# A change to a kernel

A Trainium2 kernel in Tile for eight cores. Each change is traced through the code before it is run; then its result is given, and at the end why.

## The inputs

From the reference program:

~~~python
D_MODEL = 1024
BATCH = 1
SEQ = 256
DEPTH = 2
GRID_W = 64
CTX_LEN = 256
EPS = 1e-6
ROPE_THETA = 10000.0
ROT_DIM = 32
Q_BLOCK = 128
DA_HEADS = 6
DA_DIM = ROT_DIM
DA_VDIM = 2 * DA_DIM
DA_W = DA_HEADS * DA_VDIM
MLA_HEADS = 6
MLA_Q_RANK = 256
MLA_KV_RANK = 128
MLA_NOPE = 64
MLA_ROPE = ROT_DIM
MLA_VDIM = 64
MLA_W = MLA_HEADS * MLA_VDIM
HG_HEADS = 4
HG_KDIM = 128
HG_VDIM = 64
HG_CHUNK = 64
HG_KW = HG_HEADS * HG_KDIM
HG_VW = HG_HEADS * HG_VDIM
FORGET_FLOOR = 1e-30
D_MIX = DA_W + MLA_W + HG_VW
D_IN = 3 * DA_W + MLA_Q_RANK + MLA_KV_RANK + MLA_ROPE + 3 * HG_KW + 2 * HG_VW
D_FF = 4 * D_MODEL
N_MOD = 6
kernel_name = 'hybrid_parallel_group_dit_block'
_drawn_inputs = setup_float32
def setup_float32(seed: int = 0) -> dict:
    key = jax.random.key(0)
    ks = jax.random.split(key, 24)
    f32 = jnp.float32
    def nrm(k, shape, scale):
        return jax.random.normal(k, shape, f32) * scale
    return {
        'x': nrm(ks[0], (BATCH, SEQ, D_MODEL), 1.0),
        'c': nrm(ks[1], (BATCH, D_MODEL), 1.0),
        'ctx': nrm(ks[2], (BATCH, CTX_LEN, D_MODEL), 1.0),
        'c_ctx': nrm(ks[3], (D_MODEL,), 1.0),
        'w_mod': nrm(ks[4], (DEPTH, D_MODEL, N_MOD * D_MODEL), 0.5 * D_MODEL ** -0.5),
        'b_mod': nrm(ks[5], (DEPTH, N_MOD * D_MODEL), 0.01),
        'g_mix': 1.0 + nrm(ks[6], (DEPTH, D_MODEL), 0.05),
        'g_mlp': 1.0 + nrm(ks[7], (DEPTH, D_MODEL), 0.05),
        'w_in': nrm(ks[8], (DEPTH, D_MODEL, D_IN), D_MODEL ** -0.5),
        'w_out': nrm(ks[9], (DEPTH, D_MIX, D_MODEL), D_MIX ** -0.5),
        'da_lambda': nrm(ks[10], (DEPTH, 4, DA_DIM), 0.1),
        'da_subln_g': 1.0 + nrm(ks[11], (DEPTH, DA_VDIM), 0.05),
        'mla_g_cq': 1.0 + nrm(ks[12], (DEPTH, MLA_Q_RANK), 0.05),
        'mla_g_ckv': 1.0 + nrm(ks[13], (DEPTH, MLA_KV_RANK), 0.05),
        'mla_w_uq': nrm(ks[14], (DEPTH, MLA_Q_RANK, MLA_HEADS * (MLA_NOPE + MLA_ROPE)), MLA_Q_RANK ** -0.5),
        'mla_w_ukv': nrm(ks[15], (DEPTH, MLA_KV_RANK, MLA_HEADS * (MLA_NOPE + MLA_VDIM)), MLA_KV_RANK ** -0.5),
        'hg_lower_bounds': 1.0 + nrm(ks[16], (2, DEPTH, HG_KW), 0.1),
        'hg_norm_g': 1.0 + nrm(ks[17], (DEPTH, HG_VDIM), 0.05),
        'w_ff1': nrm(ks[18], (DEPTH, D_MODEL, D_FF), D_MODEL ** -0.5),
        'w_ff2': nrm(ks[19], (DEPTH, D_FF, D_MODEL), D_FF ** -0.5),
        'g_final': 1.0 + nrm(ks[20], (D_MODEL,), 0.05),
    }
def setup_float32(seed=0):
    import zlib
    import numpy as np
    out = dict(_drawn_inputs(seed))
    spreads = {}
    factors = {'g_mix': 3.174,
     'da_lambda': 5.566,
     'da_subln_g': 5.664,
     'mla_g_cq': 8.0,
     'mla_g_ckv': 8.0,
     'hg_lower_bounds': 8.0,
     'hg_norm_g': 8.0}
    for name, (base, spread) in spreads.items():
        noise = np.random.default_rng([zlib.crc32(name.encode()), seed]).standard_normal(out[name].shape)
        drawn = base * np.exp(spread * noise) if base else spread * noise
        out[name] = jnp.asarray(drawn.astype(out[name].dtype))
    for name, factor in factors.items():
        out[name] = (out[name] * factor).astype(out[name].dtype)
    return out
def setup_inputs():
    return {k: jnp.asarray(v).astype(jnp.bfloat16) for k, v in setup_float32(0).items()}
~~~

## The kernel

This version passes the check below. Parts that the changes do not touch are left out, as marked.

~~~python
import math
import numpy as np
import ml_dtypes
from concourse import mybir, bass
AF = mybir.ActivationFunctionType
ALU = mybir.AluOpType
AX = mybir.AxisListType
BF = mybir.dt.bfloat16
HF = mybir.dt.float16
F32 = mybir.dt.float32
ALL = ("core_a", "core_b", "hbm")
GROUPS = [list(range(8))]
EPS = 1e-6
T = 32
LNF = math.log(1e-30)
LV = (1, 2, 4, 8, 16, 32, 64)
def input_shard_spec():
    return {
        "w_mod": (None, None, ALL),
        "b_mod": (None, ALL),
        "w_ff1": (None, None, ALL),
        "w_ff2": (None, ALL, None),
    }
def _const_tables():
    cols = {}
    parts = []
    n = 0
    def add(name, a):
        nonlocal n
        cols[name] = (n, n + a.shape[1])
        parts.append(a.astype(np.float32))
        n += a.shape[1]
    add("ident", np.eye(128))
    blk = np.zeros((128, 128))
    blk[:64, :64] = 1
    blk[64:, 64:] = 1
    add("blk64", blk)
    rot32 = np.zeros((32, 32))
    for d in range(32):
        if (d % 16) < 8:
            rot32[d + 8, d] = -1.0
        else:
            rot32[d - 8, d] = 1.0
    for nm, base in (("q", 0), ("k", 64)):
        sel = np.zeros((128, 128))
        rot = np.zeros((128, 128))
        for c in range(2):
            for d in range(32):
                sel[base + 32 * c + d, 64 * c + d] = 1.0
            rot[base + 32 * c: base + 32 * c + 32, 64 * c: 64 * c + 32] = rot32
        add("sel" + nm, sel)
        add("rot" + nm, rot)
    r = np.zeros((128, 32))
    r[:32] = rot32
    add("rot32", r)
    s = np.arange(128)[:, None]
    for B in LV:
        j = np.arange(64)[None, :]
        b, i = j // B, j % B
        same = (s // (2 * B)) == b
        up = (s % (2 * B)) >= B
        add("m%d" % B, (same & ~up).astype(np.float32))
    add("flip", np.eye(128)[::-1])
    return np.concatenate(parts, axis=1).astype(np.float16), cols
def _rope_tables():
    tok = np.arange(256)
    inv = (10000.0 ** (-np.arange(8, dtype=np.float32) / 8)).astype(np.float32)
    row = (tok // 64).astype(np.float32)
    col = (tok % 64).astype(np.float32)
    p = np.arange(128) % 32
    ax, f = p // 16, p % 8
    pos = np.where(ax[:, None] == 0, row[None, :], col[None, :]).astype(np.float32)
    ang = pos * inv[f][:, None]
    return np.concatenate([np.cos(ang), np.sin(ang)], axis=1).astype(np.float32)
def kernel(tc, ins, outs):
    nc = tc.nc
    from contextlib import ExitStack
    es = ExitStack()
    with es:
        W = es.enter_context(tc.sbuf_pool(name="w", bufs=1))
        WK = es.enter_context(tc.sbuf_pool(name="wk", bufs=2))
        PS = es.enter_context(tc.psum_pool(name="ps", bufs=3))
        PSH = es.enter_context(tc.psum_pool(name="psh", bufs=2))
        PSA = es.enter_context(tc.psum_pool(name="psa", bufs=1))
        K(nc, tc, ins, outs, W, WK, PS, PSH, PSA).run()
class K:
    def __init__(self, nc, tc, ins, outs, W, WK, PS, PSH, PSA):
        self.nc, self.tc, self.ins, self.out = nc, tc, ins, outs[0]
        self.W, self.WK, self.PS, self.PSH, self.PSA = W, WK, PS, PSH, PSA
    def mm(self, out, lhsT, rhs, start=False, stop=True):
        self.nc.tensor.matmul(out, lhsT=lhsT, rhs=rhs, start=start, stop=stop, skip_group_check=True)
    def zero(self, ps, n, p0=0, p1=128):
        self.mm(ps, self.zeros[:, 0:p1 - p0], self.zeros[:, 0:n], start=True)
    def ps(self, dt=F32, n=512):
        return self.PS.tile([128, n], dt, name="mm", tag="mm")
    def acc(self, kind):
        return self.PSA.tile([128, 512], F32, name="acc" + kind, tag="acc" + kind)
    def wk(self, shape, dt, name, bufs=None):
        return self.WK.tile(shape, dt, name=name, tag=name, **({"bufs": bufs} if bufs else {}))
    def bcast(self, dst, src, pattern_in, pattern_out, stream=None, kind="repeat"):
        with self.tc.collective(replica_groups=GROUPS, shared_outs=[dst], sems=1, stream=stream) as cc:
            inc = cc.remote_dma_broadcast_einops(dst, src, remote_sem=cc.sems[0], **{kind: pattern_in + " -> " + pattern_out})
            cc.wait_inc(cc.sems[0], inc, acquire=[dst])
    def ld(self, out, src, ax=None, n=1):
        if n == 1:
            return self.nc.sync.dma_start(out=out, in_=src)
        w = out.shape[ax] // n
        for i in range(n):
            c = (slice(None),) * ax + (slice(i * w, (i + 1) * w),)
            self.nc.sync.dma_start(out=out[c], in_=src[c])
    def load_first(self):
        nc, W, ins = self.nc, self.W, self.ins
        self.pid = pid = nc.sync.partition_id()
        tab, self.cc = _const_tables()
        self.cin = W.tile([128, 8, 2], BF, name="cin")
        self.ld(self.cin[:, :, 0], ins["c_ctx"].rearrange("(p k) -> p k", p=128))
        self.ld(self.cin[:, :, 1], ins["c"][0].rearrange("(p k) -> p k", p=128))
        self.wmod, self.bmod, self.wl = [None, None], [None, None], [None, None]
        self.load_mod(0)
        self.xo = W.tile([64, 1024], BF, name="xo")
        self.ld(self.xo[0:32, :], ins["ctx"][0, bass.ds(pid * 32, 32), :])
        self.ld(self.xo[32:64, :], ins["x"][0, bass.ds(pid * 32, 32), :])
        self.ctab = W.tile([128, tab.shape[1]], HF, name="ctab")
        self.ld(self.ctab[:], nc.inline_tensor(tab, name="ctab_d")[:])
        gm = self.gm = W.tile([128, 5, 8], BF, name="gm")
        for l in range(2):
            self.ld(gm[:, l, :], ins["g_mix"][l].rearrange("(k p) -> p k", p=128))
            self.ld(gm[:, 2 + l, :], ins["g_mlp"][l].rearrange("(k p) -> p k", p=128))
        self.ld(gm[:, 4, :], ins["g_final"].rearrange("(k p) -> p k", p=128))
        self.load_layer_a(0)
    def load_mod(self, l):
        v = self.ins["w_mod"][l].rearrange("(p k) c -> p k c", p=128)
        self.wmod[l] = self.WK.tile([128, 8, 768], BF, name=f"wmod{l}", tag="wmod", bufs=1)
        self.ld(self.wmod[l], v, 1, 8)
        self.bmod[l] = self.W.tile([128, 6], BF, name=f"bmod{l}")
        self.ld(self.bmod[l][:], self.ins["b_mod"][l].rearrange("(i p) -> p i", p=128))
    def load_layer_a(self, l):
        nc, W, ins, pid = self.nc, self.W, self.ins, self.pid
        d = self.wl[l] = {}
        v = ins["w_in"][l].rearrange("(k p) c -> p k c", p=128)
        def tl(name, shape, dt=BF):
            d[name] = W.tile(shape, dt, name=f"{name}{l}")
            return d[name]
        wlat = tl("wlat", [128, 8, 416])
        self.ld(wlat, v[:, :, 1152:1568], 1, 8)
        wA = tl("wA", [128, 8, 128])
        self.ld(wA[:, :, 0:64], v[:, :, bass.ds(pid * 64, 64)])
        self.ld(wA[:, :, 64:128], v[:, :, bass.ds(pid * 64 + 384, 64)])
        wV = tl("wV", [128, 8, 128])
        self.ld(wV[:, :, 0:64], v[:, :, bass.ds(pid * 64 + 768, 64)])
        self.ld(wV[:, :, 64:128], v[:, :, bass.ds((pid // 2) * 64 + 3104, 64)])
        wZ = tl("wZ", [128, 8, 128])
        self.ld(wZ[:, :, 0:64], v[:, :, bass.ds(pid * 64 + 2080, 64)])
        self.ld(wZ[:, :, 64:128], v[:, :, bass.ds(pid * 64 + 2592, 64)])
        wQ = tl("wQ", [128, 8, 64])
        self.ld(wQ[:], v[:, :, bass.ds(pid * 64 + 1568, 64)])
        if l == 0:
            rt = nc.inline_tensor(_rope_tables(), name="rope_d")
            self.rope = W.tile([128, 512], F32, name="rope")
            self.ld(self.rope[:], rt[:])
            self.ropeo = W.tile([32, 2, T], F32, name="ropeo")
            self.ld(self.ropeo[:, 0, :], rt[0:32, bass.ds(pid * 32, 32)])
            self.ld(self.ropeo[:, 1, :], rt[0:32, bass.ds(pid * 32 + 256, 32)])
        sv = tl("sv", [128, 8])
        self.ld(sv[:, 0:2], ins["mla_g_cq"][l].rearrange("(k p) -> p k", p=128))
        self.ld(sv[:, 2:3], ins["mla_g_ckv"][l].rearrange("(k p) -> p k", p=128))
        if l:
            for dr in range(2):
                self.ld(sv[64 * dr:64 * dr + 64, 3:5], ins["hg_lower_bounds"][dr, :, bass.ds(pid * 64, 64)].rearrange("y p -> p y"))
        for h in range(2):
            self.ld(sv[64 * h:64 * h + 64, 5:6], ins["da_subln_g"][l].rearrange("(p o) -> p o", o=1))
        self.ld(sv[64:128, 6:7], ins["hg_norm_g"][l].rearrange("(p o) -> p o", o=1))
        wuq = tl("wuq", [128, 2, 576])
        self.ld(wuq[:], ins["mla_w_uq"][l].rearrange("(k p) c -> p k c", p=128))
        wukv = tl("wukv", [128, 768])
        self.ld(wukv[:], ins["mla_w_ukv"][l])
        lamr = tl("lamr", [128, 128])
        self.ld(lamr[:], ins["da_lambda"][l].rearrange("a b -> (a b)").partition_broadcast(128))
        wgate = tl("wgate", [128, 8, 256])
        self.ld(wgate, v[:, :, 3360:3616], 1, 2)
    def load_layer_b(self, l):
        ins = self.ins
        d = self.wl[l]
        wo = d["wo"] = self.WK.tile([128, 8, 1024], BF, name=f"wo{l}", tag="wo", bufs=1)
        src = ins["w_out"][l]
        for i in range(2):
            c = slice(512 * i, 512 * i + 512)
            self.ld(wo[0:64, 0:4, c], src[0:256, c].rearrange("(j p) c -> p j c", p=64), 1, 2)
            self.ld(wo[64:128, 0:4, c], src[768:1024, c].rearrange("(j p) c -> p j c", p=64), 1, 2)
            self.ld(wo[:, 4:8, c], src[256:768, c].rearrange("(j p) c -> p j c", p=128), 1, 4)
        w1 = d["w1"] = self.WK.tile([128, 8, 512], BF, name=f"w1{l}", tag="w1", bufs=1)
        self.ld(w1, ins["w_ff1"][l].rearrange("(k p) c -> p k c", p=128), 1, 8)
        w2 = d["w2"] = self.WK.tile([128, 4, 1024], BF, name=f"w2{l}", tag="w2", bufs=1)
        for i in range(2):
            c = slice(512 * i, 512 * i + 512)
            self.ld(w2[:, :, c], ins["w_ff2"][l].rearrange("(k p) c -> p k c", p=128)[:, :, c], 1, 4)
    def gate_loads(self, src):
        t = self.wk([1, 16], src.dtype, "junk", bufs=4)
        return self.nc.sync.dma_start(out=t[:], in_=src)
    def setup(self):
        nc, W = self.nc, self.W
        nc.scalar.preload_act_table_set("natural_log_exp_and_others")
        self.zeros = W.tile([128, 512], BF, name="zeros")
        nc.vector.memset(self.zeros[:], 0.0)
        self.ones = W.tile([128, 128], BF, name="ones")
        nc.vector.memset(self.ones[:], 1.0)
        self.epsb = W.tile([128, 1], F32, name="epsb")
        nc.vector.memset(self.epsb[:], EPS)
        self.epsy = W.tile([128, 1], F32, name="epsy")
        nc.vector.memset(self.epsy[:], EPS / 4096)
        self.zb = W.tile([128, 1], F32, name="zb")
        nc.vector.memset(self.zb[:], 0.0)
        self.onerow = W.tile([128, 1], F32, name="onerow")
        nc.vector.memset(self.onerow[:], 0.0)
        nc.vector.memset(self.onerow[32:33, :], 64.0)
        nc.vector.memset(self.onerow[96:97, :], 64.0)
        self.load_first()
        self.identb = W.tile([128, 128], BF, name="identb")
        self.ident = self.ctab[:, self.cc["ident"][0]:self.cc["ident"][1]]
        nc.vector.tensor_copy(self.identb[:], self.ident)
        e = self.wk([128, 16], F32, "ce")
        cin = self.cin[:].rearrange("p k g -> p (k g)")
        nc.scalar.activation(e[:], cin, AF.Exp, scale=-1.0)
        nc.vector.tensor_scalar(e[:], e[:], 1.0, None, ALU.add)
        nc.vector.reciprocal(e[:], e[:])
        self.sc = W.tile([128, 8, 2], HF, name="sc")
        nc.vector.tensor_tensor(self.sc[:].rearrange("p k g -> p (k g)"), e[:], cin, ALU.mult)
        self.xT = [W.tile([128, 8, T], F32, name=f"xT{g}") for g in range(2)]
        pt = self.ps(BF, 1024)
        for k in range(8):
            nc.tensor.transpose(pt[:, k * 64:(k + 1) * 64], self.xo[0:64, k * 128:(k + 1) * 128], self.identb[0:64, 0:64])
        for g in range(2):
            nc.vector.tensor_copy(self.xT[g][:], pt[:, 0:512].rearrange("p (k g t) -> p g k t", k=8, g=2)[:, g])
    def tab(self, name):
        a, b = self.cc[name]
        return self.ctab[:, a:b]
    def mods(self, l):
        nc, W = self.nc, self.W
        ps = self.ps()
        for i in range(6):
            for k in range(8):
                self.mm(ps[:, 2 * i:2 * i + 2], self.wmod[l][:, k, i * 128:(i + 1) * 128], self.sc[:, k, :], start=(k == 0))
        own = W.tile([128, 6, 2], F32, name=f"modown{l}")
        nc.vector.tensor_tensor(own[:], ps[:, 0:12].rearrange("p (i g) -> p i g", g=2),
                                self.bmod[l][:].unsqueeze(2).to_broadcast([128, 6, 2]), ALU.add)
        m = W.tile([128, 8, 12], F32, name=f"mod{l}")
        self.bcast(m[:], own[:].rearrange("p i g -> p (i g)"), "R p c", "S p R c", stream="m")
        yield 4.5
        mv = m[:].rearrange("p r c -> p (r c)").rearrange("p (j k g) -> p j k g", j=6, g=2)
        A = W.tile([128, 2, 8, 2], F32, name=f"modA{l}")
        for u, (jj, gi) in enumerate(((1, l), (4, 2 + l))):
            nc.vector.scalar_tensor_tensor(A[:, u], mv[:, jj], 1.0, self.gm[:, gi, :].unsqueeze(2).to_broadcast([128, 8, 2]),
                                           ALU.add, ALU.mult)
        self.mod[l] = mv
        self.modA[l] = A
        yield 0.3
        yield ("set", f"mod{l}")
    def layer_prep(self, l):
        nc, W = self.nc, self.W
        d = self.wl[l]
        li = 0.8 - 0.6 * math.exp(-0.3 * l)
        t = self.wk([128, 2, 32], F32, "lamt")
        lv = d["lamr"][:].rearrange("p (a b c) -> p a b c", a=2, b=2)
        nc.vector.tensor_tensor(t[:], lv[:, :, 0, :], lv[:, :, 1, :], ALU.mult)
        s = self.wk([128, 2], F32, "lams")
        nc.vector.tensor_reduce(s[:], t[:], AX.X, ALU.add)
        nc.scalar.activation(s[:], s[:], AF.Exp)
        nl = d["nlam"] = W.tile([128, 1], F32, name=f"nlam{l}")
        nc.vector.scalar_tensor_tensor(nl[:], s[:, 1:2], -li, s[:, 0:1], ALU.add, ALU.subtract)
        lb = d["lb"] = W.tile([128, 2], F32, name=f"lb{l}")
        if l == 0:
            nc.vector.memset(lb[:, 0:1], 0.0)
        else:
            nc.vector.tensor_tensor(lb[:, 1:2], d["sv"][:, 3:4], d["sv"][:, 4:5], ALU.subtract)
            nc.scalar.activation(lb[:, 1:2], lb[:, 1:2], AF.Exp)
            nc.vector.tensor_scalar(lb[:, 1:2], lb[:, 1:2], 1.0, None, ALU.add)
            nc.vector.reciprocal(lb[:, 0:1], lb[:, 1:2])
        nc.vector.tensor_scalar(lb[:, 1:2], lb[:, 0:1], -1.0, 1.0, ALU.mult, ALU.add)
        gv = d["gv"] = self.W.tile([128, 3], F32, name=f"gv{l}")
        nc.vector.tensor_scalar(gv[:, 0:1], d["sv"][:, 5:6], 1.0 - li, None, ALU.mult)
        nc.vector.tensor_copy(gv[0:64, 1:2], gv[0:64, 0:1])
        nc.vector.tensor_copy(gv[64:128, 1:2], d["sv"][64:128, 6:7])
        gf = d["gf"] = W.tile([128, 3], F32, name=f"gf{l}")
        nc.vector.tensor_copy(gf[:], d["sv"][:, 0:3])
        pt = self.ps(BF, 1024)
        for h in range(6):
            nc.tensor.transpose(pt[0:64, h * 128:(h + 1) * 128], d["wukv"][:, h * 128:h * 128 + 64], self.identb[:])
        wk = d["wukT"] = W.tile([64, 6, 128], BF, name=f"wukT{l}")
        nc.vector.tensor_copy(wk[:].rearrange("p h c -> p (h c)"), pt[0:64, 0:768])
    def norm(self, l, g, u):
        nc = self.nc
        x = self.xT[g]
        A, B = (lambda: self.modA[l][:, u, :, g].unsqueeze(2).to_broadcast([128, 8, T]),
                lambda: self.mod[l][:, 3 * u, :, g].unsqueeze(2).to_broadcast([128, 8, T]))
        early = l == 0 and u == 0
        sq = self.wk([128, 8, T], BF, "nsq")
        nc.scalar.activation(sq[:], x[:], AF.Square)
        xa = self.wk([128, 8, T], F32, "nxa")
        if not early:
            nc.vector.tensor_tensor(xa[:], x[:], A(), ALU.mult)
        yield 0.5
        ps = self.ps()
        for k in range(8):
            self.mm(ps[:, 0:T], self.ones[:], sq[:, k, :], start=(k == 0))
        r = self.rstd(ps[:, 0:T], 1.0 / 1024, [128, T], "nr")
        yield 1.1
        rb = r[:].unsqueeze(1).to_broadcast([128, 8, T])
        nc.vector.tensor_tensor(xa[:], x[:] if early else xa[:], rb, ALU.mult)
        if early:
            yield ("wait", f"mod{l}")
            nc.vector.tensor_tensor(xa[:], xa[:], A(), ALU.mult)
        h = self.W.tile([128, 8, T], BF if u else HF, name=f"h{l}{g}{u}")
        nc.vector.tensor_tensor(h[:], xa[:], B(), ALU.add)
        yield 0.8
        return h
    def recip(self, out, src):
        self.nc.scalar.activation(out, src, AF.Ln)
        self.nc.scalar.activation(out, out, AF.Exp, scale=-1.0)
    def rstd(self, src, scale, shape, name, eps=None):
        nc = self.nc
        r = self.wk(shape, F32, name)
        p = shape[0]
        nc.scalar.activation(r[:], src, AF.Ln, bias=(eps or self.epsb)[0:p, :], scale=scale)
        nc.scalar.activation(r[:], r[:], AF.Exp, scale=-0.5)
        return r
    def latents(self, l, g, h, need_q):
        nc, d = self.nc, self.wl[l]
        ps = self.ps()
        pl = ps[:].rearrange("p (c t) -> p c t", t=T)
        for c in range(4):
            if c < 2 and not need_q:
                continue
            lo, hi = (128 * c, 128 * c + 128) if c < 3 else (384, 416)
            for k in range(8):
                self.mm(pl[0:hi - lo, c, :], d["wlat"][:, k, lo:hi], h[:, k, :], start=(k == 0))
        c0 = 0 if need_q else 2
        sq = self.wk([128, 3, T], BF, "lsq")
        if need_q:
            nc.scalar.activation(sq[:, 0:2, :], pl[:, 0:2, :], AF.Square, scale=1.0 / 16)
        nc.scalar.activation(sq[:, 2, :], pl[:, 2, :], AF.Square, scale=128 ** -0.5)
        yield 1.8
        p2 = self.ps()
        for c in range(c0, 3):
            self.mm(p2[:, (c // 2) * T:(c // 2 + 1) * T], self.ones[:], sq[:, c, :], start=(c in (c0, 2)))
        s0 = (c0 // 2) * T
        r = self.rstd(p2[:, s0:2 * T], 1.0, [128, 2 * T - s0], f"lr{need_q}")
        yield 0.8
        lat = self.W.tile([128, 2, T], HF, name=f"lat{l}{g}")
        nc.vector.memset(lat[:, 1, :], 0.0)
        nc.vector.memset(lat[32:33, 1, :], 64.0)
        nc.vector.scalar_tensor_tensor(lat[:, 0, :], pl[:, 2, :], d["gf"][:, 2:3], r[:, T - s0:2 * T - s0], ALU.mult, ALU.mult)
        if g == 0:
            nc.scalar.copy(lat[0:32, 1, :], pl[0:32, 3, :])
        else:
            self.rope_small(lat[0:32, 1, :], pl[0:32, 3, :], 1)
        latg = self.W.tile([128, 2, 8, T], HF, name=f"latg{l}{g}")
        self.bcast(latg[:], lat[:], "R p a t", "S p a R t", stream=f"l{g}")
        yield ("spawn", self.ckt_of(l, g, latg))
        yield 0.6
        if need_q:
            yield from self.queries(l, g, pl, r)
    def ckt_of(self, l, g, latg):
        nc = self.nc
        yield 3.0
        ckt = self.W.tile([128, 2, 128], HF, name=f"ckt{l}{g}")
        pt = self.ps(HF, 1024)
        for j in range(2):
            nc.tensor.transpose(pt[:, j * 128:(j + 1) * 128], latg[:, 0, 4 * j:4 * j + 4, :].rearrange("p r t -> p (r t)"), self.ident)
        nc.vector.tensor_copy(ckt[:].rearrange("p j c -> p (j c)"), pt[:, 0:256])
        self.latg[l, g], self.ckt[l, g] = latg, ckt
        yield ("set", f"lat{l}{g}")
    def queries(self, l, g, pl, r):
# ... lines 373 to 375 left out
            nc.vector.scalar_tensor_tensor(cqn[:, c, :], pl[:, c, :], d["gf"][:, c:c + 1], r[:, 0:T], ALU.mult, ALU.mult)
# ... lines 377 to 388 left out
        qr = self.W.tile([33, 192], HF, name=f"qr{l}{g}")
# ... lines 390 to 397 left out
        qa = self.W.tile([128, 192], HF, name=f"qa{l}{g}")
# ... lines 399 to 401 left out
        yield ("set", f"q{l}{g}")
    def rope_small(self, dst, src, nh):
        nc = self.nc
        b = self.wk([32, 192], HF, "rsb")[:, 0:nh * T]
        nc.scalar.copy(b, src)
        pr = self.ps()
        self.mm(pr[0:32, 0:nh * T], self.tab("rot32")[0:32, :], b, start=True)
        t1 = self.wk([32, 192], F32, "rs1", bufs=1)[:, 0:nh * T]
        t2 = self.wk([32, 192], F32, "rs2", bufs=1)[:, 0:nh * T]
        v = lambda a: a.rearrange("p (h t) -> p h t", t=T)
        cs = lambda i: self.ropeo[:, i, :].unsqueeze(1).to_broadcast([32, nh, T])
        nc.vector.tensor_tensor(v(t1), v(src), cs(0), ALU.mult)
        nc.vector.tensor_tensor(v(t2), v(pr[0:32, 0:nh * T]), cs(1), ALU.mult)
        nc.vector.tensor_tensor(dst, t1, t2, ALU.add)
    def gate(self, l, g, h):
        nc, d = self.nc, self.wl[l]
        ps = self.ps()
        for hh in range(4):
            for k in range(8):
                self.mm(ps[64:128, hh * T:(hh + 1) * T], d["wgate"][:, k, hh * 64:hh * 64 + 64], h[:, k, :], start=(k == 0))
        yield 1.4
        e = self.wk([128, 128], F32, "ge")
        nc.vector.tensor_scalar(e[64:128, :], ps[64:128, 0:128], -80.0, None, ALU.max)
        nc.scalar.activation(e[64:128, :], e[64:128, :], AF.Exp, scale=-1.0)
        nc.scalar.activation(e[64:128, :], e[64:128, :], AF.Ln, bias=1.0)
        nc.scalar.activation(e[64:128, :], e[64:128, :], AF.Exp, scale=-1.0)
        sg = self.W.tile([128, 128], F32, name=f"sg{l}{g}")
        nc.vector.tensor_tensor(sg[64:128, :], e[64:128, :], ps[64:128, 0:128], ALU.mult)
        self.sg[l, g] = sg
        yield 0.5
    def proj(self, l, g, hT, need_q):
        nc, d = self.nc, self.wl[l]
        rhs = lambda k: hT[:, k, :]
        P = {}
        ps = self.ps()
        for k in range(8):
            self.mm(ps[:, 0:256], d["wA"][:, k, :], rhs(k), start=(k == 0))
        Kt = self.W.tile([128, 256], HF, name=f"Kt{l}{g}")
        Qt = self.W.tile([128, 256], HF, name=f"Qt{l}{g}")
# ... lines 441 to 449 left out
        for i, (nm, t) in enumerate((("q", Qt), ("k", Kt))):
            if nm == "q" and not need_q:
                continue
            self.mm(p2[:, i * 256:(i + 1) * 256], self.tab("sel" + nm), a[:], start=True, stop=(g == 0))
            if g == 1:
                self.mm(p2[:, i * 256:(i + 1) * 256], self.tab("rot" + nm), b[:])
            nc.scalar.activation(t[0:97, :], p2[0:97, i * 256:(i + 1) * 256], AF.Identity,
                                 bias=(self.onerow if nm == "k" else self.zb)[0:97, :])
        self.Kt[l, g], self.Qt[l, g] = Kt, Qt
        yield 1.2
        Va = self.W.tile([128, 2, 128], HF, name=f"Va{l}{g}")
        hV = self.W.tile([128, 2, 64], HF, name=f"hV{l}{g}")
        nc.vector.memset(Va[:, :, 64:128], 64.0)
        pv = self.ps()
        for j in range(2):
            for k in range(8):
                self.mm(pv[:, j * 128:(j + 1) * 128], hT[:, k, 128 * j:128 * j + 128], d["wV"][:, k, :], start=(k == 0))
        pvv = pv[:, 0:256].rearrange("p (j c) -> p j c", j=2)
        nc.scalar.copy(Va[:, :, 0:64], pvv[:, :, 0:64])
        nc.vector.tensor_copy(hV[:], pvv[:, :, 64:128])
        self.Va[l, g] = Va
        yield ("set", f"kv{l}{g}")
        yield 2.0
        hVr = self.W.tile([128, 2, 64], HF, name=f"hVr{l}{g}")
# ... lines 474 to 491 left out
        KF = self.W.tile([128, 256], HF, name=f"KF{l}{g}")
        nc.vector.tensor_scalar(KF[:], f[:], -1.0, 1.0, ALU.mult, ALU.add)
        P["f"], P["KF"] = f, KF
        yield 1.0
        if need_q:
            pq = self.ps()
            for k in range(8):
                self.mm(pq[0:64, 0:256], d["wQ"][:, k, :], rhs(k), start=(k == 0))
            qs = self.wk([128, 256], HF, "qs")
            nc.scalar.copy(qs[0:64, :], pq[0:64, 0:256])
            nc.scalar.copy(qs[64:128, :], pq[0:64, 0:256][:, ::-1])
            kb = self.wk([64, 256], HF, "kb")
            nc.scalar.copy(kb[:], KF[64:128, ::-1])
            nc.gpsimd.tensor_tensor(kb[:], kb[:], KF[0:64, :], ALU.add)
            QG = self.W.tile([128, 2, 256], HF, name=f"QG{l}{g}")
            nc.gpsimd.memset(QG[:], 0.0)
            for dd in range(2):
                rr = slice(64 * dd, 64 * dd + 64)
                nc.gpsimd.tensor_tensor(QG[rr, dd, :], qs[rr, :], f[rr, :], ALU.mult)
            P["qs"], P["kb"], P["QG"] = qs, kb, QG
        yield 1.0
        return P
    def hg(self, l, g, P, need_q):
        nc = self.nc
        KF, Tt = P["KF"], P["f"]
        hV, hVr = self.hV[l, g], self.hVr[l, g]
        Ts = [Tt]
        for B in LV:
            nb = 128 // B
            tv = Ts[-1][:, 0:2 * nb].rearrange("p (b h) -> p b h", h=2)
            Tn = self.wk([128, nb], F32, f"T{B}")
            nc.gpsimd.tensor_tensor(Tn[:], tv[:, :, 0], tv[:, :, 1], ALU.mult)
            Ts.append(Tn)
        if need_q:
            QG = P["QG"]
# ... lines 527 to 532 left out
            MA = self.wk([128, 256], HF, "MA", bufs=3)
            nc.vector.tensor_tensor(MA[:].rearrange("p (j c) -> p j c", j=2), ph[:, 0:256].rearrange("p (j c) -> p j c", j=2),
                                    self.ident.unsqueeze(1).to_broadcast([128, 2, 128]), ALU.mult)
            def diag(MA=MA):
                for j in range(2):
                    self.mm(o[:, j * 128:(j + 1) * 128], hV[:, j, :], MA[:, j * 128:(j + 1) * 128])
            after = diag
            yield 0.4
        for u, B in enumerate(LV + (128,)):
# ... lines 542 to 544 left out
            if need_q:
                ph = self.hgp()
                MA = self.wk([128, 256], HF, "MA", bufs=3)
                if B < 128:
                    for j in range(2):
                        c = slice(j * 128, (j + 1) * 128)
                        self.mm(ph[:, c].rearrange("p (d b i) -> p d b i", d=2, i=B), KF[:, c],
                                QG[:, :, c].rearrange("p d (b h i) -> p d b h i", h=2, i=B)[:, :, :, 1, :], start=True)
                else:
                    self.mm(ph[:, 0:256].rearrange("p (d c) -> p d c", d=2), KF[:, 0:128], QG[:, :, 128:256], start=True)
            kv = v(KF[:])[:, :, 0, :]
            if g == 0 or B < 128:
                nc.vector.tensor_tensor(kv, kv, tv[:, :, 1:2].to_broadcast([128, nb, B]), ALU.mult)
            if need_q and (g == 1 or B < 128):
                for dd in range(2):
                    rr = slice(64 * dd, 64 * dd + 64)
                    qv = v(QG[rr, dd, :])[:, :, 1, :]
                    nc.gpsimd.tensor_tensor(qv, qv, tv[rr, :, 0:1].to_broadcast([64, nb, B]), ALU.mult)
            if need_q:
                if B < 128:
                    mk = self.tab("m%d" % B).unsqueeze(1).to_broadcast([128, 4, 64])
                    nc.vector.tensor_tensor(MA[:].rearrange("p (d c) -> p d c", c=64),
                                            ph[:, 0:256].rearrange("p (d c) -> p d c", c=64), mk, ALU.mult)
                else:
                    nc.scalar.copy(MA[:], ph[:, 0:256])
                after()
                def after(MA=MA, B=B, v=v):
                    if B == 128:
                        self.mm(o[:, 128:256], hV[:, 0, :], MA[:, 0:128])
                        self.mm(o[:, 0:128], hVr[:, 0, :], MA[:, 128:256][:, ::-1])
                        return
                    bi = lambda ap: ap.rearrange("p (b i) -> p b i", i=B)
                    for j in range(2):
                        m = lambda x, d: MA[:, x * 128 + d * 64:x * 128 + d * 64 + 64]
                        oo = v(o[:, j * 128:(j + 1) * 128])
                        self.mm(oo[:, :, 1, :], hV[:, j, :], bi(m(j, 0)))
                        self.mm(oo[:, :, 0, :], hVr[:, 1 - j, :], bi(m(1 - j, 1))[:, ::-1, ::-1])
# ... lines 582 to 589 left out
        else:
            yield ("wait", f"kfc{l}")
            KFc = self.KFc[l]
            MX = self.wk([128, 2, 512], HF, "MX", bufs=1)
# ... lines 594 to 606 left out
    def hgp(self):
        return self.PSH.tile([128, 512], F32, name="hgp", tag="hgp")
    def da(self, l, g):
        nc, d, ys = self.nc, self.wl[l], self.ys[l, g]
        yield ("wait", f"kv{l}0")
        if g:
            yield ("wait", f"da{l}0") if l == 0 else 0.0
        kgs = (0,) if g == 0 else (0, 1)
        nk = 256 * len(kgs)
        Q = self.Qt[l, g]
# ... lines 617 to 635 left out
        OT = self.acc("d")
        self.zero(OT[:], 512)
        pend = None
        for kg in kgs:
            for c in range(2):
# ... lines 641 to 646 left out
                if pend:
                    pend()
                def pend(c=c, kg=kg, pt=pt):
                    for kt in range(2):
                        self.mm(OT[:, c * 256:(c + 1) * 256], self.Va[l, kg][:, kt, :], pt[:, kt * 256:(kt + 1) * 256])
# ... lines 652 to 664 left out
    def mla(self, l, g):
# ... lines 666 to 669 left out
        for kg in kgs:
            yield ("wait", f"lat{l}{kg}")
        if g and l == 0:
            yield ("wait", f"mla{l}0")
# ... lines 674 to 689 left out
        OL = self.acc("m")
# ... lines 691 to 706 left out
        on = self.wk([128, 192], HF, "mon")
# ... lines 708 to 711 left out
        for hh in range(6):
            self.mm(po[64 * (hh % 2):64 * (hh % 2) + 64, (hh // 2) * T:(hh // 2 + 1) * T],
                    d["wukv"][:, hh * 128 + 64:hh * 128 + 128], on[:, hh * T:(hh + 1) * T], start=True)
        Y = self.Y[l, g]
        nc.scalar.copy(Y[:, 5:8, :], po[:, 0:96].rearrange("p (c t) -> p c t", t=T))
        yield 0.5
        yield ("set", f"mla{l}{g}")
    def outproj(self, l, g, yr):
        nc, d = self.nc, self.wl[l]
        Y = self.Y[l, g]
        Y0 = self.wk([128, 6, T], F32, "Y0")
        nc.vector.memset(Y0[64:128, 4:6, :], 0.0)
        nc.scalar.copy(Y0[0:64, :, :], yr[0:64, 0:6, :])
        hv = yr[64:128, :, :].rearrange("p (h k) t -> p h k t", k=2)
        nc.vector.tensor_tensor(Y0[64:128, 0:4, :], hv[:, :, 0, :], hv[:, :, 1, :], ALU.add)
        sq = self.wk([128, 6 * T], BF, "ysq")
        nc.scalar.activation(sq[:], Y0[:].rearrange("p a t -> p (a t)"), AF.Square)
        yield 0.8
        ps = self.ps()
        self.mm(ps[:, 0:192], self.tab("blk64"), sq[:], start=True)
        r = self.rstd(ps[:, 0:192], 1.0 / 64, [128, 192], "yr", self.epsy)
        yield 0.9
        rv = r[:].rearrange("p (a t) -> p a t", t=T)
        gv = d["gv"]
        nc.vector.scalar_tensor_tensor(Y[0:64, 0:5, :], Y0[0:64, 0:5, :], gv[0:64, 1:2], rv[0:64, 0:5, :], ALU.mult, ALU.mult)
        nc.vector.scalar_tensor_tensor(Y[64:128, 4, :], Y0[0:64, 5, :], gv[0:64, 1:2], rv[0:64, 5, :], ALU.mult, ALU.mult)
        t = self.wk([128, 4, T], F32, "yt")
# ... lines 739 to 748 left out
    def resid(self, l, g, po, j):
        nc = self.nc
        t = self.wk([128, 8, T], F32, "rt", bufs=1)
        nc.vector.tensor_tensor(t[:], po[:, 0:256].rearrange("p (d t) -> p d t", t=T),
                                self.mod[l][:, j, :, g].unsqueeze(2).to_broadcast([128, 8, T]), ALU.mult)
        nc.vector.tensor_tensor(self.xT[g][:], self.xT[g][:], t[:], ALU.add)
    def mlp(self, l, g):
# ... lines 756 to 768 left out
        sd = self.WK.tile([128, 8, 8, T], HF, name=f"sd{l}{g}", tag="sd", bufs=2)
# ... lines 770 to 782 left out
        rc = self.WK.tile([128, 8, 8 * T], HF, name=f"rc{l}{g}", tag="rc", bufs=2)
# ... lines 784 to 790 left out
    def gather_h(self, l, g, h, u):
        hT = self.WK.tile([128, 8, 8 * T], BF if u else HF, name=f"hT{l}{g}{u}", tag="hT", bufs=3)
        self.bcast(hT[:].rearrange("p k (r t) -> p k r t", t=T), h[:], "R p k t", "S p k R t", stream=f"g{g}")
        return hT
    def stream(self, g):
        for l in range(2):
            need = not (l == 1 and g == 0)
            if l:
                yield ("wait", f"mod{l}")
            h = yield from self.norm(l, g, 0)
            hT = self.gather_h(l, g, h, 0)
            yield ("spawn", self.latents(l, g, h, need))
            if need:
                yield ("spawn", self.gate(l, g, h))
            yield 3.6
            P = yield from self.proj(l, g, hT, need)
            if g:
                self.load_more(l)
            if not need:
                yield from self.hg(l, g, P, need)
                return
            self.ys[l, g] = self.W.tile([128, 256], HF, name=f"ys{l}{g}")
            self.Y[l, g] = self.W.tile([128, 8, T], HF, name=f"Y{l}{g}")
# ... lines 814 to 820 left out
            yr = self.W.tile([128, 8, T], HF, name=f"yr{l}{g}")
            self.bcast(yr[:], self.ys[l, g][:].rearrange("p (s t) -> p s t", t=T), "R p S t", "S p R t", stream=f"y{g}", kind="rearrange")
            yield 2.3
            yield ("wait", f"mla{l}{g}")
            yield from self.outproj(l, g, yr)
            yield from self.mlp(l, g)
        self.final()
    def load_more(self, l):
        with self.tc.issue_after(self.gate_loads(self.Kt[l, 1][0:1, 0:16]).ins):
            self.load_layer_b(l)
            if l == 0:
                self.load_mod(1)
                self.load_layer_a(1)
    def second(self):
        yield ("wait", "da01")
        yield from self.mods(1)
    def prep(self, l):
        if l:
            yield ("wait", "da01")
            yield 3.0
        self.layer_prep(l)
        yield 1.0
    @staticmethod
    def run_all(gens):
        act = [[0.0, i, g] for i, g in enumerate(gens)]
        n, done, blocked = len(act), {}, {}
        while act:
            cur = min(act, key=lambda a: (a[0], a[1]))
            try:
                v = next(cur[2])
            except StopIteration:
                act.remove(cur)
                continue
            if not isinstance(v, tuple):
                cur[0] += v
            elif v[0] == "spawn":
                act.append([cur[0], n, v[1]])
                n += 1
            elif v[0] == "set":
                done[v[1]] = cur[0]
                for b in blocked.pop(v[1], []):
                    b[0] = max(b[0], cur[0])
                    act.append(b)
            elif v[1] in done:
                cur[0] = max(cur[0], done[v[1]])
            else:
                act.remove(cur)
                blocked.setdefault(v[1], []).append(cur)
        assert not blocked, blocked.keys()
    def final(self):
# ... lines 871 to 874 left out
        ps = self.ps()
# ... lines 876 to 882 left out
        pt = self.ps(BF, 1024)
        for k in range(8):
            nc.tensor.transpose(pt[0:T, k * 128:(k + 1) * 128], xb[:, k, :], self.identb[:])
        orow = self.W.tile([T, 1024], BF, name="orow")
        nc.vector.tensor_copy(orow[:, 0:512], pt[0:T, 0:512])
        nc.scalar.copy(orow[:, 512:1024], pt[0:T, 512:1024])
        of = self.WK.tile([128, 8, 1024], BF, name="of", tag="wo", bufs=1)[0:T]
        self.bcast(of, orow[:], "R t c", "S t R c", stream="out")
        nc.sync.dma_start(out=self.out[0].rearrange("(r t) c -> t r c", t=T), in_=of)
    def run(self):
        self.latg, self.ckt, self.qa, self.qr, self.sg, self.Kt, self.Qt = ({} for _ in range(7))
        self.Va, self.hV, self.hVr, self.Y, self.ys, self.KFc = ({} for _ in range(6))
        self.mod, self.modA = {}, {}
        E = mybir.EngineType
        with self.tc.manual_schedule(engines={E.PE, E.Activation, E.DVE}):
            self.setup()
            self.run_all([self.mods(0), self.stream(0), self.stream(1), self.prep(0), self.second(), self.prep(1)])
~~~

## The check

Each version is built for the chip and then run in the instruction-level simulator with its race detector on. The run must end, and the outputs must be finite and agree with the reference within bounds. A version can fail by a data race, a semaphore race, a deadlock, NaN or inf, wrong values, a read of memory that it has not written, or a refusal by the build. The simulator fills memory that was never written with NaN and refuses most reads of bytes that still belong to an earlier tile. Tile gives a tile its slot at its first write; tiles of one tag take their slots in the order in which the code first writes them, while other ready work may be reordered; a deadlock over slots is found when the kernel is built.

## Change 1, to the kernel above

~~~diff
--- before.py
+++ after.py
@@ -112,72 +112,87 @@
         nc, W, ins = self.nc, self.W, self.ins
         self.pid = pid = nc.sync.partition_id()
         tab, self.cc = _const_tables()
+        self.identb = W.tile([128, 128], BF, name="identb")
         self.cin = W.tile([128, 8, 2], BF, name="cin")
         self.ld(self.cin[:, :, 0], ins["c_ctx"].rearrange("(p k) -> p k", p=128))
         self.ld(self.cin[:, :, 1], ins["c"][0].rearrange("(p k) -> p k", p=128))
-        self.wmod, self.bmod, self.wl = [None, None], [None, None], [None, None]
-        self.load_mod(0)
+        self.wmod, self.bmod = {}, {}
+        self.wl = [{}, {}]
         self.xo = W.tile([64, 1024], BF, name="xo")
         self.ld(self.xo[0:32, :], ins["ctx"][0, bass.ds(pid * 32, 32), :])
         self.ld(self.xo[32:64, :], ins["x"][0, bass.ds(pid * 32, 32), :])
+        self.ld(self.identb[:], nc.inline_tensor(np.eye(128).astype(ml_dtypes.bfloat16), name="ident_d")[:])
+        self.load_mod(0)
+        self.gm = W.tile([128, 5, 8], BF, name="gm")
+        self.load_gain(0, "g_mix", 0)
+        self.load_lat(0)
         self.ctab = W.tile([128, tab.shape[1]], HF, name="ctab")
-        self.ld(self.ctab[:], nc.inline_tensor(tab, name="ctab_d")[:])
-        gm = self.gm = W.tile([128, 5, 8], BF, name="gm")
-        for l in range(2):
-            self.ld(gm[:, l, :], ins["g_mix"][l].rearrange("(k p) -> p k", p=128))
-            self.ld(gm[:, 2 + l, :], ins["g_mlp"][l].rearrange("(k p) -> p k", p=128))
-        self.ld(gm[:, 4, :], ins["g_final"].rearrange("(k p) -> p k", p=128))
-        self.load_layer_a(0)
+        self.ctab_d = nc.inline_tensor(tab, name="ctab_d")
+        self.rope_d = nc.inline_tensor(_rope_tables(), name="rope_d")
+        self.rope = W.tile([128, 512], F32, name="rope")
+        self.ropeo = W.tile([32, 2, T], F32, name="ropeo")
+    def load_gain(self, i, name, l=None):
+        src = self.ins[name] if l is None else self.ins[name][l]
+        self.ld(self.gm[:, i, :], src.rearrange("(k p) -> p k", p=128))
+    def tl(self, l, name, shape, dt=BF):
+        self.wl[l][name] = self.W.tile(shape, dt, name=f"{name}{l}")
+        return self.wl[l][name]
     def load_mod(self, l):
         v = self.ins["w_mod"][l].rearrange("(p k) c -> p k c", p=128)
         self.wmod[l] = self.WK.tile([128, 8, 768], BF, name=f"wmod{l}", tag="wmod", bufs=1)
         self.ld(self.wmod[l], v, 1, 8)
         self.bmod[l] = self.W.tile([128, 6], BF, name=f"bmod{l}")
         self.ld(self.bmod[l][:], self.ins["b_mod"][l].rearrange("(i p) -> p i", p=128))
-    def load_layer_a(self, l):
-        nc, W, ins, pid = self.nc, self.W, self.ins, self.pid
-        d = self.wl[l] = {}
-        v = ins["w_in"][l].rearrange("(k p) c -> p k c", p=128)
-        def tl(name, shape, dt=BF):
-            d[name] = W.tile(shape, dt, name=f"{name}{l}")
-            return d[name]
-        wlat = tl("wlat", [128, 8, 416])
-        self.ld(wlat, v[:, :, 1152:1568], 1, 8)
-        wA = tl("wA", [128, 8, 128])
+    def win(self, l):
+        return self.ins["w_in"][l].rearrange("(k p) c -> p k c", p=128)
+    def load_lat(self, l):
+        ins = self.ins
+        wlat = self.tl(l, "wlat", [128, 8, 416])
+        self.ld(wlat, self.win(l)[:, :, 1152:1568], 1, 8)
+        sv = self.tl(l, "sv", [128, 8])
+        self.ld(sv[:, 0:2], ins["mla_g_cq"][l].rearrange("(k p) -> p k", p=128))
+        self.ld(sv[:, 2:3], ins["mla_g_ckv"][l].rearrange("(k p) -> p k", p=128))
+    def load_qkv(self, l):
+        v, pid = self.win(l), self.pid
+        wA = self.tl(l, "wA", [128, 8, 128])
         self.ld(wA[:, :, 0:64], v[:, :, bass.ds(pid * 64, 64)])
         self.ld(wA[:, :, 64:128], v[:, :, bass.ds(pid * 64 + 384, 64)])
-        wV = tl("wV", [128, 8, 128])
+        if l == 0:
+            rt = self.rope_d
+            self.ld(self.ctab[:], self.ctab_d[:])
+            self.ld(self.ropeo[:, 0, :], rt[0:32, bass.ds(pid * 32, 32)])
+            self.ld(self.ropeo[:, 1, :], rt[0:32, bass.ds(pid * 32 + 256, 32)])
+        wV = self.tl(l, "wV", [128, 8, 128])
         self.ld(wV[:, :, 0:64], v[:, :, bass.ds(pid * 64 + 768, 64)])
         self.ld(wV[:, :, 64:128], v[:, :, bass.ds((pid // 2) * 64 + 3104, 64)])
-        wZ = tl("wZ", [128, 8, 128])
+    def load_rest(self, l):
+        ins, v, pid, sv = self.ins, self.win(l), self.pid, self.wl[l]["sv"]
+        wukv = self.tl(l, "wukv", [128, 768])
+        self.ld(wukv[:], ins["mla_w_ukv"][l])
+        wuq = self.tl(l, "wuq", [128, 2, 576])
+        self.ld(wuq, ins["mla_w_uq"][l].rearrange("(k p) c -> p k c", p=128), 1, 2)
+        if l == 0:
+            self.ld(self.rope[:], self.rope_d[:])
+        wZ = self.tl(l, "wZ", [128, 8, 128])
         self.ld(wZ[:, :, 0:64], v[:, :, bass.ds(pid * 64 + 2080, 64)])
         self.ld(wZ[:, :, 64:128], v[:, :, bass.ds(pid * 64 + 2592, 64)])
-        wQ = tl("wQ", [128, 8, 64])
+        wQ = self.tl(l, "wQ", [128, 8, 64])
         self.ld(wQ[:], v[:, :, bass.ds(pid * 64 + 1568, 64)])
-        if l == 0:
-            rt = nc.inline_tensor(_rope_tables(), name="rope_d")
-            self.rope = W.tile([128, 512], F32, name="rope")
-            self.ld(self.rope[:], rt[:])
-            self.ropeo = W.tile([32, 2, T], F32, name="ropeo")
-            self.ld(self.ropeo[:, 0, :], rt[0:32, bass.ds(pid * 32, 32)])
-            self.ld(self.ropeo[:, 1, :], rt[0:32, bass.ds(pid * 32 + 256, 32)])
-        sv = tl("sv", [128, 8])
-        self.ld(sv[:, 0:2], ins["mla_g_cq"][l].rearrange("(k p) -> p k", p=128))
-        self.ld(sv[:, 2:3], ins["mla_g_ckv"][l].rearrange("(k p) -> p k", p=128))
         if l:
             for dr in range(2):
                 self.ld(sv[64 * dr:64 * dr + 64, 3:5], ins["hg_lower_bounds"][dr, :, bass.ds(pid * 64, 64)].rearrange("y p -> p y"))
         for h in range(2):
             self.ld(sv[64 * h:64 * h + 64, 5:6], ins["da_subln_g"][l].rearrange("(p o) -> p o", o=1))
         self.ld(sv[64:128, 6:7], ins["hg_norm_g"][l].rearrange("(p o) -> p o", o=1))
-        wuq = tl("wuq", [128, 2, 576])
-        self.ld(wuq[:], ins["mla_w_uq"][l].rearrange("(k p) c -> p k c", p=128))
-        wukv = tl("wukv", [128, 768])
-        self.ld(wukv[:], ins["mla_w_ukv"][l])
-        lamr = tl("lamr", [128, 128])
+        lamr = self.tl(l, "lamr", [128, 128])
         self.ld(lamr[:], ins["da_lambda"][l].rearrange("a b -> (a b)").partition_broadcast(128))
-        wgate = tl("wgate", [128, 8, 256])
-        self.ld(wgate, v[:, :, 3360:3616], 1, 2)
+        wgate = self.tl(l, "wgate", [128, 8, 256])
+        self.ld(wgate, v[:, :, 3360:3616], 1, 4)
+        if l == 0:
+            self.load_gain(2, "g_mlp", 0)
+            self.load_gain(1, "g_mix", 1)
+            self.load_gain(3, "g_mlp", 1)
+            self.load_gain(4, "g_final")
     def load_layer_b(self, l):
         ins = self.ins
         d = self.wl[l]
@@ -196,7 +211,7 @@
             self.ld(w2[:, :, c], ins["w_ff2"][l].rearrange("(k p) c -> p k c", p=128)[:, :, c], 1, 4)
     def gate_loads(self, src):
         t = self.wk([1, 16], src.dtype, "junk", bufs=4)
-        return self.nc.sync.dma_start(out=t[:], in_=src)
+        return self.nc.sync.dma_start(out=t[:, 0:src.shape[1]], in_=src)
     def setup(self):
         nc, W = self.nc, self.W
         nc.scalar.preload_act_table_set("natural_log_exp_and_others")
@@ -215,9 +230,7 @@
         nc.vector.memset(self.onerow[32:33, :], 64.0)
         nc.vector.memset(self.onerow[96:97, :], 64.0)
         self.load_first()
-        self.identb = W.tile([128, 128], BF, name="identb")
         self.ident = self.ctab[:, self.cc["ident"][0]:self.cc["ident"][1]]
-        nc.vector.tensor_copy(self.identb[:], self.ident)
         e = self.wk([128, 16], F32, "ce")
         cin = self.cin[:].rearrange("p k g -> p (k g)")
         nc.scalar.activation(e[:], cin, AF.Exp, scale=-1.0)
@@ -243,6 +256,9 @@
         own = W.tile([128, 6, 2], F32, name=f"modown{l}")
         nc.vector.tensor_tensor(own[:], ps[:, 0:12].rearrange("p (i g) -> p i g", g=2),
                                 self.bmod[l][:].unsqueeze(2).to_broadcast([128, 6, 2]), ALU.add)
+        if l == 0:
+            with self.tc.issue_after(self.gate_loads(own[0:1, :, :].rearrange("p i g -> p (i g)")).ins):
+                self.load_qkv(0)
         m = W.tile([128, 8, 12], F32, name=f"mod{l}")
         self.bcast(m[:], own[:].rearrange("p i g -> p (i g)"), "R p c", "S p R c", stream="m")
         yield 4.5
@@ -259,6 +275,15 @@
         nc, W = self.nc, self.W
         d = self.wl[l]
         li = 0.8 - 0.6 * math.exp(-0.3 * l)
+        gf = d["gf"] = W.tile([128, 3], F32, name=f"gf{l}")
+        nc.vector.tensor_copy(gf[:], d["sv"][:, 0:3])
+        yield 1.5
+        pt = self.ps(BF, 1024)
+        for h in range(6):
+            nc.tensor.transpose(pt[0:64, h * 128:(h + 1) * 128], d["wukv"][:, h * 128:h * 128 + 64], self.identb[:])
+        wk = d["wukT"] = W.tile([64, 6, 128], BF, name=f"wukT{l}")
+        nc.vector.tensor_copy(wk[:].rearrange("p h c -> p (h c)"), pt[0:64, 0:768])
+        yield 4.0
         t = self.wk([128, 2, 32], F32, "lamt")
         lv = d["lamr"][:].rearrange("p (a b c) -> p a b c", a=2, b=2)
         nc.vector.tensor_tensor(t[:], lv[:, :, 0, :], lv[:, :, 1, :], ALU.mult)
@@ -280,13 +305,6 @@
         nc.vector.tensor_scalar(gv[:, 0:1], d["sv"][:, 5:6], 1.0 - li, None, ALU.mult)
         nc.vector.tensor_copy(gv[0:64, 1:2], gv[0:64, 0:1])
         nc.vector.tensor_copy(gv[64:128, 1:2], d["sv"][64:128, 6:7])
-        gf = d["gf"] = W.tile([128, 3], F32, name=f"gf{l}")
-        nc.vector.tensor_copy(gf[:], d["sv"][:, 0:3])
-        pt = self.ps(BF, 1024)
-        for h in range(6):
-            nc.tensor.transpose(pt[0:64, h * 128:(h + 1) * 128], d["wukv"][:, h * 128:h * 128 + 64], self.identb[:])
-        wk = d["wukT"] = W.tile([64, 6, 128], BF, name=f"wukT{l}")
-        nc.vector.tensor_copy(wk[:].rearrange("p h c -> p (h c)"), pt[0:64, 0:768])
     def norm(self, l, g, u):
         nc = self.nc
         x = self.xT[g]
@@ -346,8 +364,8 @@
         r = self.rstd(p2[:, s0:2 * T], 1.0, [128, 2 * T - s0], f"lr{need_q}")
         yield 0.8
         lat = self.W.tile([128, 2, T], HF, name=f"lat{l}{g}")
-        nc.vector.memset(lat[:, 1, :], 0.0)
-        nc.vector.memset(lat[32:33, 1, :], 64.0)
+        nc.gpsimd.memset(lat[:, 1, :], 0.0)
+        nc.gpsimd.memset(lat[32:33, 1, :], 64.0)
         nc.vector.scalar_tensor_tensor(lat[:, 0, :], pl[:, 2, :], d["gf"][:, 2:3], r[:, T - s0:2 * T - s0], ALU.mult, ALU.mult)
         if g == 0:
             nc.scalar.copy(lat[0:32, 1, :], pl[0:32, 3, :])
@@ -415,6 +433,7 @@
         nc.vector.tensor_tensor(dst, t1, t2, ALU.add)
     def gate(self, l, g, h):
         nc, d = self.nc, self.wl[l]
+        yield 11.0 if l == 0 else 1.0
         ps = self.ps()
         for hh in range(4):
             for k in range(8):
@@ -459,7 +478,7 @@
         yield 1.2
         Va = self.W.tile([128, 2, 128], HF, name=f"Va{l}{g}")
         hV = self.W.tile([128, 2, 64], HF, name=f"hV{l}{g}")
-        nc.vector.memset(Va[:, :, 64:128], 64.0)
+        nc.gpsimd.memset(Va[:, :, 64:128], 64.0)
         pv = self.ps()
         for j in range(2):
             for k in range(8):
@@ -502,12 +521,12 @@
             nc.scalar.copy(qs[64:128, :], pq[0:64, 0:256][:, ::-1])
             kb = self.wk([64, 256], HF, "kb")
             nc.scalar.copy(kb[:], KF[64:128, ::-1])
-            nc.gpsimd.tensor_tensor(kb[:], kb[:], KF[0:64, :], ALU.add)
+            nc.vector.tensor_tensor(kb[:], kb[:], KF[0:64, :], ALU.add)
             QG = self.W.tile([128, 2, 256], HF, name=f"QG{l}{g}")
             nc.gpsimd.memset(QG[:], 0.0)
             for dd in range(2):
                 rr = slice(64 * dd, 64 * dd + 64)
-                nc.gpsimd.tensor_tensor(QG[rr, dd, :], qs[rr, :], f[rr, :], ALU.mult)
+                (nc.vector if dd else nc.gpsimd).tensor_tensor(QG[rr, dd, :], qs[rr, :], f[rr, :], ALU.mult)
             P["qs"], P["kb"], P["QG"] = qs, kb, QG
         yield 1.0
         return P
@@ -559,7 +578,7 @@
                 for dd in range(2):
                     rr = slice(64 * dd, 64 * dd + 64)
                     qv = v(QG[rr, dd, :])[:, :, 1, :]
-                    nc.gpsimd.tensor_tensor(qv, qv, tv[rr, :, 0:1].to_broadcast([64, nb, B]), ALU.mult)
+                    (nc.vector if dd else nc.gpsimd).tensor_tensor(qv, qv, tv[rr, :, 0:1].to_broadcast([64, nb, B]), ALU.mult)
             if need_q:
                 if B < 128:
                     mk = self.tab("m%d" % B).unsqueeze(1).to_broadcast([128, 4, 64])
@@ -720,7 +739,7 @@
         nc, d = self.nc, self.wl[l]
         Y = self.Y[l, g]
         Y0 = self.wk([128, 6, T], F32, "Y0")
-        nc.vector.memset(Y0[64:128, 4:6, :], 0.0)
+        nc.gpsimd.memset(Y0[64:128, 4:6, :], 0.0)
         nc.scalar.copy(Y0[0:64, :, :], yr[0:64, 0:6, :])
         hv = yr[64:128, :, :].rearrange("p (h k) t -> p h k t", k=2)
         nc.vector.tensor_tensor(Y0[64:128, 0:4, :], hv[:, :, 0, :], hv[:, :, 1, :], ALU.add)
@@ -798,6 +817,9 @@
             if l:
                 yield ("wait", f"mod{l}")
             h = yield from self.norm(l, g, 0)
+            if g and l == 0:
+                with self.tc.issue_after(self.gate_loads(h[0:1, 0, 0:16]).ins):
+                    self.load_rest(0)
             hT = self.gather_h(l, g, h, 0)
             yield ("spawn", self.latents(l, g, h, need))
             if need:
@@ -830,7 +852,9 @@
             self.load_layer_b(l)
             if l == 0:
                 self.load_mod(1)
-                self.load_layer_a(1)
+                self.load_lat(1)
+                self.load_qkv(1)
+                self.load_rest(1)
     def second(self):
         yield ("wait", "da01")
         yield from self.mods(1)
@@ -838,8 +862,9 @@
         if l:
             yield ("wait", "da01")
             yield 3.0
-        self.layer_prep(l)
-        yield 1.0
+        else:
+            yield 5.8
+        yield from self.layer_prep(l)
     @staticmethod
     def run_all(gens):
         act = [[0.0, i, g] for i, g in enumerate(gens)]
~~~

### Trace

1. The diff, hunk by hunk.
   - `load_first`: `identb` becomes a DMA target. The containers change to `{}` and `[{}, {}]`. `gm` gets only `load_gain(0, "g_mix", 0)`. `load_lat(0)` is called here. The `ctab`, `rope` and `ropeo` tiles are declared without loads.
   - Loaders: `load_layer_a` splits into `load_lat` (`wlat`, `sv` 0:3), `load_qkv` (`wA`, `ctab`, `ropeo`, `wV`) and `load_rest` (`wukv`, `wuq`, `rope`, `wZ`, `wQ`, the rest of `sv`, `lamr`, `wgate`, `gm` columns 2, 1, 3, 4).
   - `gate_loads`: writes `t[:, 0:src.shape[1]]`, tag `junk`, 4 slots.
   - `setup`: the `identb` copy goes away.
   - `mods`: for l = 0, a gate on `own`, then `load_qkv(0)`.
   - `layer_prep`: becomes a generator; `gf` and `wukT` come first, with yields of 1.5 and 4.0.
   - `latents`, `proj`, `outproj`: memsets move to GpSimd.
   - `gate`: a first yield of 11.0 or 1.0.
   - `proj`, `hg`: some `kb`, `QG` and `qv` work moves to the Vector engine.
   - `stream`: for g = 1, l = 0, a gate on `h`, then `load_rest(0)`.
   - `load_more`, `prep`: call the split pieces; `prep(0)` yields 5.8 first.

2. Is `identb` written before its first read? `self.ld(self.identb[:], ...)` stands in `load_first`, which `setup` calls before the transposes of `xo`. The inline array is 128x128 bfloat16 and the tile is [128, 128] BF, so no cast occurs on the sync queue. Closed.

3. Does anything read `ctab` before `load_qkv(0)`? In `setup`, `self.ident = self.ctab[...]` only takes a slice, and the `tensor_copy` that read it is gone. `run_all` starts with index 0, `mods(0)`, at time 0.0. Its first segment runs to `yield 4.5` and includes `load_qkv(0)`. The later users, such as `ckt_of` and `rope_small`, run after 5.6. Closed by the position of `self.load_qkv(0)` ahead of the first yield.

4. Gate shapes. `own[0:1, :, :]` rearranged is [1, 12] F32, so the destination is `t[:, 0:12]` of a [1, 16] F32 tile. `h[0:1, 0, 0:16]` is [1, 16] HF, as `h` is HF for u = 0. The `Kt` gate is [1, 16] HF. There are four gate calls in all: `own`, `h`, `Kt` for l = 0, `Kt` for l = 1. `junk` has 4 slots, so no slot is reused. Closed.

5. Can a gate wait on a load placed behind it? The `own` gate needs `wmod`, `bmod`, `cin` and their products, all loaded in `load_first`. The `h` gate needs `xT`, `modA` and `mod`. `modA` reads `gm`, so the `gm` columns have to be followed by name.

6. Which columns does `mods(0)` read? The loop is `for u, (jj, gi) in enumerate(((1, l), (4, 2 + l)))`, reading `self.gm[:, gi, :]`. With l = 0:
   - u = 0 reads `gm[:, 0, :]`, written by `load_gain(0, "g_mix", 0)` in `load_first`.
   - u = 1 reads `gm[:, 2, :]`.

   The only writer of column 2 is now `self.load_gain(2, "g_mlp", 0)` inside `load_rest`, under `if l == 0`.

7. When is `load_rest(0)` traced? It stands in `stream(1)` after `h = yield from self.norm(l, g, 0)`. For l = 0, u = 0, `early` is true and `norm` yields `("wait", f"mod{l}")` at 0.5 + 1.1 = 1.6. `mod0` is set by `mods(0)` only after both passes of the `modA` loop: time 4.5 for the loop, `yield 0.3`, then the set at 4.8. `stream(1)` resumes at 4.8, yields 0.8 and calls `load_rest(0)` at 5.6. The read of column 2 is therefore traced at 4.5 and its first write at 5.6. This holds by dependency, not merely by the chosen times: the writer's call sits behind a set that follows the read.

8. Could the DMA overtake the read? Tile records the later DMA as a write after a read of those bytes, so it must wait for the Vector instruction. The gate adds to this: `issue_after(self.gate_loads(h[0:1, 0, 0:16]).ins)` waits on `h`, which is computed from `modA`. In the previous code all five columns were loaded in `load_first`. No memset covers `gm`, and the tile comes from pool `W` with `bufs=1`, as its own tag. Column 2 is thus unwritten when `scalar_tensor_tensor` for u = 1 reads it, on every schedule. Finding: a read of 128 x 8 bfloat16 values that were never written, filled with NaN by the simulator.

9. The remaining `gm` columns: l = 1 reads columns 1 and 3, at `mods(1)` after `da01`, long after 5.6. Column 4 is for `final`, whose lines are partly left out, but it runs last. Only column 2 is early.

10. Are the `layer_prep(0)` keys ready? `gf` is set at 5.8 from `sv[:, 0:3]`, loaded in `load_lat`. `latents` starts at 5.6 and reads `gf` after 1.8 + 0.8, at 8.2. `wukT` is built at 7.3 from `wukv`, whose load is called at 5.6; `queries` starts at 8.8. `nlam` and `lb` come at 11.3. `proj` starts at 9.2, and its gate work after `yield 1.2` and `yield 2.0` is not before 12.4. Part of it is left out, so the exact read of `lb` is not claimed. No missing key appears in the printed lines.

11. Layer 1: `gf` at `da01` + 3.0 and `wukT` at + 4.5, while `mod1` comes at + 4.8, so `latents` and `queries` follow. `load_lat(1)` runs before `load_rest(1)` in `load_more`, so `sv` exists. Closed.

12. The moved elementwise work: `memset` on `lat`, `Va` and `Y0` targets SBUF, and the Trainium skill's PSUM page bars GpSimd only from PSUM. `QG[rr, dd, :]` with dd = 1 reads `qs[64:128]` and `f[64:128]`; both start in one quadrant, so the Vector hang condition for inputs in different quadrants does not arise. `kb` and `KF[0:64]` both start at partition 0. Closed. The later `gate` yield only shifts trace order, giving `wgate` (called at 5.6) more time.

13. Weighing. The only fault found is column 2 of `gm`, met early in the run, when the second `modA` instruction executes. It is certain on every schedule, since the only write is ordered after the read. NaN would then follow into `modA[:, 1]` and the MLP norm, but the unwritten read is the first event and the cause. The forecast is a failure by reading memory that has not been written, with NaN on the way as its possible other face.

Verdict before the run: it reads memory that it has not written, or goes out of bounds (chance of passing: 3 in 100).

### Result

The version read memory that it had not written, or went out of bounds.

~~~text
concourse.bass_interp.WorkerFailure: Worker process crashed during simulation: 1 (exit code 1), 2 (exit code 1), 3 (exit code 1), 4 (exit code 1), 5 (exit code 1), 6 (exit code 1)
Worker 1 raised RuntimeError: Attempt to read data for sbuf tensor gm_147 (id: 17) accessed memory that's uninitialized
(The other workers' errors are in this exception's `raised`, and on stderr.)
~~~

## Trying a fix

Step 8, on the columns of step 6, found this fault. The message's `gm_147` is the tile `gm`; its uninitialized bytes are column 2, first loaded by `self.load_gain(2, "g_mlp", 0)` in `load_rest`. Loading it in `load_first` beside column 0 serves both reads of `mods(0)`.

~~~diff
--- before.py
+++ after.py
@@ -126,4 +126,5 @@
         self.gm = W.tile([128, 5, 8], BF, name="gm")
         self.load_gain(0, "g_mix", 0)
+        self.load_gain(2, "g_mlp", 0)
         self.load_lat(0)
         self.ctab = W.tile([128, tab.shape[1]], HF, name="ctab")
@@ -190,5 +191,4 @@
         self.ld(wgate, v[:, :, 3360:3616], 1, 4)
         if l == 0:
-            self.load_gain(2, "g_mlp", 0)
             self.load_gain(1, "g_mix", 1)
             self.load_gain(3, "g_mlp", 1)
~~~

Columns 0 and 2 are now both written in `load_first`, ahead of `mods(0)`; columns 1 and 3 still precede `mods(1)`. The number of loads and the tile space stay the same. The failing version was built, so missing keys and slot deadlocks are unlikely. What remains is a fault hidden after the `modA` read, such as an ordering fault in the GpSimd memsets of `lat`; the overlapping GpSimd writes of `QG` already passed before. A pass is likely. Chance of passing: 88 in 100.

The patched version passed the check.

The run confirms the cause and the patch for the simulator; the patched version was not run on a chip. The patch cures the fault: the second read of `mods(0)` now waits for a DMA traced before it. It gives up only the postponement of one small load. The other postponed `gm` columns stay in `load_rest(0)`, and no other printed line needs the same mending.

## Why change 1 failed

The rule comes from the code's program order and from how the dependencies are recorded: they follow the order in which accesses are traced, and a read with no earlier write has no producer to wait for. A load traced later can only be ordered behind the read. Before the change, `load_first` loaded all five columns of `gm` ahead of `mods(0)`, which protected this read.

On a chip (not run) the failing version would multiply the MLP scale by whatever bytes SBUF held, so the MLP branch of layer 0 would be wrong there too, unless those bytes happened to hold the right gains.

The trace in hindsight. The forecast was right, and by the real cause. Steps 6 to 8 decided it, and they hold.

Step 10 rested partly on left-out lines of `proj` and `queries`, and said so for `proj`. Step 12 tested the moved memsets only for PSUM and did not weigh the order of the two on `lat`. The second starts at partition 32, which another Q7 core therefore serves than in the first, and the Trainium skill's GPSIMD page says that consecutive Pool instructions are no barrier between the cores. Whether a wait stands between the two is not shown in the printed lines. In the kernel before the change, `QG` already had such a pair.

The pass of the patched version settles the doubts on `identb`, `ctab`, the gates, the layer 1 keys and the moved Pool and Vector work for the simulator, all together and none alone; it settles nothing about the chip.

To carry over. When a block of loads is split and part of it is postponed, list for each tile, and for each separately loaded part of one, the first read in traced order, with the loop's index values filled in, and check that its load is called before that read.
